# Token mixer, routed experts, feed-forward, gated recurrence and attention on 512 tokens

A Trainium2 kernel in Tile, and a series of changes to it. Each change is traced through the code, then its result is given.

The kernel keeps the 512 token rows in `h` as four tiles of 128 and runs the mixer, the mixture of experts, feed-forward, recurrent and attention stages over them. `dense` multiplies weights split into high and low float32r parts into four PSUM tiles, and `add_h` adds the results to `h`. In `moe`, `columns` and `logits` form the router logits, `choose` picks two experts per token, `place` ranks tokens with matmuls, and 16 pairs of expert blocks run with a runtime loop for overflow blocks. Tile derives the semaphores and grants slots by tag, while `s.after` and `in_order` add issue-order edges between chosen instructions. The PSUM tags that matter in the router are `aux`, `gu` with two slots and `dn` with four.

## The inputs

The reference program's inputs, by name, type and shape:

~~~text
x: float32 [1, 512, 1024]
norm1_g: float32 [1, 1024]
w_in: float32 [1, 1024, 3080]
conv_qk: float32 [1, 4, 1024]
b_igate: float32 [1, 4]
b_fgate: float32 [1, 4]
g_mlstm_out: float32 [1, 512]
g_gmlp_v: float32 [1, 512]
w_spatial: float32 [1, 8, 128, 128]
b_spatial: float32 [1, 8, 128]
g_gmlp_out: float32 [1, 512]
w_out: float32 [1, 1024, 1024]
norm2_g: float32 [1, 1024]
w_router_group: float32 [1, 1024, 4]
b_router_group: float32 [1, 4]
w_router_expert: float32 [1, 1024, 32]
b_router_expert: float32 [1, 32]
w_gate: float32 [1, 32, 1024, 512]
w_up: float32 [1, 32, 1024, 512]
w_down: float32 [1, 32, 512, 1024]
final_g: float32 [1024]
norm_mix_2: float32 [2, 1024]
norm_ffn_2: float32 [2, 1024]
hgrn_w_in_2: float32 [1, 1024, 4096]
hgrn_lb_logits_2: float32 [3, 1024]
hgrn_out_norm_2: float32 [1, 128]
hgrn_w_out_2: float32 [1, 1024, 1024]
attn_w_qkv_2: float32 [1, 1024, 4608]
attn_w_out_2: float32 [1, 1536, 1024]
ffn_w_in_2: float32 [2, 1024, 5632]
ffn_w_down_2: float32 [2, 2816, 1024]
final_norm_2: float32 [1024]
~~~

## The kernel

This version passes the check below. Parts that the changes do not touch are left out, as marked.

~~~python
from contextlib import ExitStack
import math
import numpy as np
import concourse.bass as bass
import concourse.tile as tile
from concourse import mybir
import concourse._compat as _compat
def _warn_once_fixed(msg, *args, **kwargs):
    pass
_compat.warn_once_per_call_stack = _warn_once_fixed
_compat.log.warn_once_per_call_stack = _warn_once_fixed
FT = mybir.dt.float32
FR = mybir.dt.float32r
BF = mybir.dt.bfloat16
I32 = mybir.dt.int32
AF = mybir.ActivationFunctionType
OP = mybir.AluOpType
AX = mybir.AxisListType
ET = mybir.EngineType
PSUM = bass.MemoryType.PSUM
EPS = 1e-6
MAGIC = float(0x5F3759DF)
def unit_list(ws):
    return [(w, u) for w in ws for u in range(2)]
class Kern:
    def __init__(s, tc, a):
        s.tc, s.nc, s.a = tc, tc.nc, a
        s.slot = 0
    def after(s, later, earlier):
        s.tc.add_manual_dep(later.ins, earlier.ins.name,
                            mybir.DependencyInfo(mybir.DependencyClass.NoSync, mybir.DependencyReason.DATA),
                            reason="issue order")
    def rsqrt(s, ss, scale, n, out=None, pool=None):
        v, sm = s.nc.vector, pool or s.small
        m = sm.tile([128, n], FT, name=f"rs_m{n}")
        v.tensor_scalar(m, ss, scale, EPS, op0=OP.mult, op1=OP.add)
        if out is None:
            y = sm.tile([128, n], FT, name=f"rs_y{n}")
# ... lines 39 to 42 left out
        t = sm.tile([128, n], FT, name=f"rs_t{n}")
# ... lines 44 to 64 left out
    def wload(s, src, parts=None, w=None):
# ... lines 66 to 70 left out
        if tag is None:
            w = []
            for i, nm in enumerate(("wH", "wL")):
                t = s.whl.tile([128, 1024], FR, name=nm)
# ... lines 75 to 77 left out
        else:
            pool, tag = tag
            w = pool.tile([128, 2048], FT, name="raw", tag=tag, bufs=1)
# ... lines 81 to 90 left out
    def wgain(s, src):
        pool, tag = s.slots[s.slot % len(s.slots)]
        s.slot += 1
        w = pool.tile([128, 2048], FT, name="raw", tag=tag, bufs=1)
        return s.row_bcast(w[:, 0:1024], src, 1024)
    def part(s, w, k):
        if isinstance(w, list):
            w, k = w[k // 2], k % 2
        return w[:, k * 512:(k + 1) * 512]
    def wsplit(s, w, u, g=None, eng=None, then=None):
        with s.tc.high_priority(offset=s.ahead):
            H = s.whl.tile([128, 1024], FR, name="wH", bufs=s.wbufs)
            L = s.whl.tile([128, 1024], FR, name="wL", bufs=s.wbufs)
# ... lines 104 to 110 left out
    def split_x(s):
        H = s.xp.tile([128, 8, 512], FR, name="xH")
        L = s.xp.tile([128, 8, 512], FR, name="xL")
        return H, L
    def transpose_rows(s, h, i, x, halves=(0, 4)):
        nc = s.nc
        for k in halves:
            ps = s.ps.tile([128, 4, 128], FT, name="aux")
# ... lines 119 to 123 left out
    def row_scales(s, h, rc, i, c=None, then=None, halves=False):
        nc = s.nc
        c = i if c is None else c
        sq = s.junk.tile([128, 1024], BF, name="junk")
        ss = s.small.tile([128, 1], FT, name="ss")
        if halves:
            s2 = s.small.tile([128, 1], FT, name="ss")
            nc.scalar.activation(sq[:, 0:512], h[:, i, 0:512], AF.Square, accum_out=s2)
            r = nc.scalar.activation(sq[:, 512:], h[:, i, 512:], AF.Square, accum_out=ss)
            nc.vector.tensor_add(ss, ss, s2)
        else:
            r = nc.scalar.activation(sq, h[:, i], AF.Square, accum_out=ss)
            if then:
                s.after(r, then)
        s.rsqrt(ss, 1.0 / 1024, 1, out=rc[:, c:c + 1])
        return r
    def finish(s, h, pool, gain, out):
        nc = s.nc
        split = (0, 0, 1024, 512)
        def scale(i):
            o = pool.tile([128, 1024], FT, name="o", bufs=4)
            r = s.small.tile([128, 1], FT, name="r1")
# ... lines 146 to 165 left out
    def spread(s, rc, pool, then=None):
        ps = s.ps.tile([128, 4, 128], FT, name="aux")
        for i in range(4):
            t = s.nc.tensor.transpose(ps[:, i], rc[:, i:i + 1].to_broadcast([128, 128]), s.ident)
            if then:
                s.after(t, then)
        rb = pool.tile([128, 512], FT, name="rb")
        s.nc.scalar.copy(rb, ps.rearrange("p a b -> p (a b)"))
        return rb
    def norm_x(s, h):
        x = s.split_x()
        rc = s.small.tile([128, 4], FT, name="rc", bufs=2)
# ... lines 178 to 183 left out
    def col(s, pool, src, n, name):
        t = pool.tile([128, n], FT, name=name)
        s.nc.scalar.dma_start(t, src)
        return t
    def dense(s, units, act, token_major, ks=None, blocks=False, g=None, order=None, pre=None):
        nc = s.nc
        out = []
        for _ in range(4):
            o = s.pm.tile([128, 512], FT, name="mm")
            out.append(o)
        aH, aL = act
        n = len(units) * 2
        W = dict(pre or {})
        def split(ui):
            if ui not in W:
                w, u = units[ui]
                W[ui] = s.wsplit(w, u, None if g is None else g[:, 2 * ui:2 * ui + 2])
            return W[ui]
        seen = [0] * 4
        s.mms = []
        for k, j in order or [(k, j) for k in range(n) for j in range(4)]:
            H, L = split(k // 2)
# ... lines 206 to 215 left out
            for p, (l, r) in enumerate(ops):
                s.mms.append(nc.tensor.matmul(out[j], l, r, start=(seen[j] == 0 and p == 0),
                                              stop=(seen[j] == n - 1 and p == 2)))
            seen[j] += 1
        return out
    def add_h(s, h, i, n, o, rc=None):
        hs = h[:, i, n * 512:(n + 1) * 512]
        with s.tc.high_priority(offset=s.evac):
            if rc is None:
                s.added = s.nc.vector.tensor_add(hs, o, hs)
            else:
                s.added = s.nc.vector.scalar_tensor_tensor(hs, o, rc[:, i:i + 1], hs, op0=OP.mult, op1=OP.add)
    def out_rows(s, h, w, act, k0=0, rc=None):
        nc = s.nc
        W = [s.wsplit(w, n) for n in range(2)]
        aH, aL = act
        for i in range(4):
            js = slice(i * 128, (i + 1) * 128)
            for n in range(2):
                o = s.pm.tile([128, 512], FT, name="mm")
                H, L = W[n]
# ... lines 237 to 241 left out
    def out_tiles(s, h, ws, act, rc=None):
        W = [[s.wsplit(w, u) for u in range(2)] for w in ws]
        aH, aL = act
        for i in range(4):
            js = slice(i * 128, (i + 1) * 128)
            for n in range(2):
                o = s.pm.tile([128, 512], FT, name="mm")
                for k in range(4):
                    H, L = W[n][k // 2]
# ... lines 251 to 254 left out
    def out_half(s, h, n, w, act, ks, rc=None, tiles=False):
        order = [(k, i) for i in range(4) for k in range(4)] if tiles else None
        o = s.dense(unit_list([w]), act, True, ks=ks, order=order)
        for i in range(4):
            s.add_h(h, i, n, o[i], rc)
    def row_bcast(s, t, src, n):
        s.nc.scalar.dma_start(t, bass.AP(tensor=src.tensor, offset=src.offset, ap=[[0, 128], [1, n]]))
        return t
    def bcast(s, pool, src, n, tag="big", bufs=3):
        t = pool.tile([128, n], FT, name="bc", tag=tag, bufs=bufs)
        return s.row_bcast(t, src, n)
def mixer(s, h, later):
# ... lines 267 to 271 left out
    for i in range(4):
        nc.sync.dma_start(h[:, i], a["x"][i * 128:(i + 1) * 128])
        if i in (0, 3):
            Wv.append(s.wload(a["w_in"][len(Wv)]))
    g1 = s.col(cst, a["norm1_g"], 8, "g1")
    rc = s.small.tile([128, 4], FT, name="rc", bufs=2)
# ... lines 278 to 281 left out
    cv = cst.tile([128, 8, 4], FT, name="cv")
    nc.scalar.dma_start(cv, a["conv"])
    wif = s.wk.tile([128, 8, 128], FT, name="wif", tag="big", bufs=2)
    nc.scalar.dma_start(wif, a["w_if"])
    bif = cst.tile([4, 2], FT, name="bif")
    nc.scalar.dma_start(bif, a["b_if"])
    gv = s.bcast(cst, a["g_gmlp_v"], 512, "gv", 1)
    gy = cst.tile([128, 8], FT, name="gy")
    nc.scalar.dma_start(gy, a["g_y"])
    bs = cst.tile([128, 8], FT, name="bs")
    nc.scalar.dma_start(bs, a["b_sp"])
    wsp = cst.tile([128, 8, 128], FT, name="wsp")
    nc.scalar.dma_start(wsp, a["w_sp"])
    sel = cst.tile([36, 4, 128], FR, name="sel")
# ... lines 296 to 298 left out
    va = cst.tile([128, 4, 4, 130], FT, name="va")
# ... lines 300 to 305 left out
    qk = cst.tile([128, 8, 512], FT, name="qk")
    xp = s.wk.tile([128, 2, 515], FT, name="xpad", tag="big", bufs=2)
    v.memset(xp[:, :, 0:3], 0.0)
    for c in range(2):
        o = s.dense(unit_list([s.wload(a["w_in"][2 * c + 2 + i]) for i in range(2)]), x, False, g=g1)
        for j in range(4):
# ... lines 312 to 314 left out
            acc = s.wk.tile([128, 512], FT, name="t2")
# ... lines 316 to 320 left out
    wH = s.whl.tile([128, 8, 128], FR, name="wH")
    wL = s.whl.tile([128, 8, 128], FR, name="wL")
    for k in range(8):
        s.evac_split(wH[:, k], wL[:, k], wif[:, k], g1[:, k:k + 1])
    gp = s.pm.tile([128, 512], FT, name="mm")
# ... lines 326 to 328 left out
    ir = cst.tile([4, 512], FT, name="ir")
    lf = cst.tile([4, 512], FT, name="lf")
# ... lines 331 to 333 left out
    so = cst.tile([128, 4, 512], FT, name="so")
# ... lines 335 to 337 left out
    ab = s.wk.tile([4, 512], FT, name="row")
    v.tensor_scalar(ab, lf, 0.0, None, op0=OP.min)
    t = s.wk.tile([4, 512], FT, name="row")
# ... lines 341 to 344 left out
    M = cst.tile([4, 512], FT, name="M")
    v.tensor_tensor_scan(M, lf, ir, 0.0, op0=OP.add, op1=OP.max)
    ones = s.wk.tile([4, 512], FT, name="row")
    v.memset(ones, 1.0)
    rowA, colB = [], cst.tile([128, 4, 4], FT, name="colB")
    pc = s.ps.tile([128, 8, 4], FT, name="aux")
    for J in range(4):
        n = 512 - 128 * J
        r = s.wk.tile([4, 512], FT, name="rowA", tag="row")[:, :n]
        v.tensor_tensor_scan(r, ones[:, :n], lf[:, 128 * J:], 0.0, op0=OP.mult, op1=OP.add)
        cb = s.wk.tile([4, 128], FT, name="cb")
        v.tensor_sub(cb, ir[:, 128 * J:128 * J + 128], r[:, 0:128])
        v.tensor_sub(r, r, M[:, 128 * J:])
        rs = cst.tile([36, n], FR, name=f"rowA{J}")
        nc.gpsimd.memset(rs.bitcast(FT), 0.0)
        s.evac_split(rs[0:4], rs[32:36], r)
        nc.tensor.transpose(pc[:, J, :], cb, s.ident[0:4, 0:4])
        nc.tensor.transpose(pc[:, 4 + J, :], M[:, 128 * J:128 * J + 128], s.ident[0:4, 0:4])
        rowA.append(rs)
    v.tensor_copy(colB, pc[:, 0:4])
    eM = cst.tile([128, 4, 4], FT, name="eM")
    nc.scalar.activation(eM, pc[:, 4:8], AF.Exp, scale=-1.0)
    z = so.rearrange("p i (h d) -> p i h d", h=4)
    nq = cst.tile([128, 4, 4], FT, name="nq")
    for hd in range(4):
        PT = []
        for J in range(4):
            n = 512 - 128 * J
            S = s.ps.tile([128, 512], FT, name="aux")
            nc.tensor.matmul(S[:, :n], qk[:, 4 + hd, 128 * J:128 * J + 128], qk[:, hd, 128 * J:], start=True, stop=True)
            R = s.ps.tile([128, 512], FT, name="aux")
            nc.tensor.matmul(R[:, :n], sel[:, hd], rowA[J], start=True, stop=True)
            E = s.wk.tile([128, 512], FT, name="t2")
# ... lines 378 to 380 left out
            pt = s.wk.tile([128, n], FT, name=f"pt{J}")
            v.scalar_tensor_tensor(pt, S[:, :n], 128.0 ** -0.5, E[:, :n], op0=OP.mult, op1=OP.mult)
            PT.append(pt)
        for I0 in (0, 2):
            N = s.ps.tile([128, 2, 130], FT, name="aux")
# ... lines 386 to 391 left out
    vg = cst.tile([128, 4, 512], FT, name="vg")
    o = s.dense(unit_list([s.wload(a["w_in"][8 + i]) for i in range(2)]), x, True, g=g1)
    vss = cst.tile([128, 4], FT, name="vss")
    for i in range(4):
        nc.scalar.activation(vg[:, i], o[i], AF.Gelu_apprx_tanh, scale=rc[:, i:i + 1])
        sq = s.wk.tile([128, 512], FT, name="t2")
# ... lines 398 to 401 left out
    u = cst.tile([128, 4, 512], FT, name="u")
# ... lines 403 to 405 left out
    aq = cst.tile([128, 4, 4], FT, name="aq")
# ... lines 407 to 410 left out
    zss = cst.tile([128, 4, 4], FT, name="zss")
    zz = so
    for i in range(4):
        sq = s.wk.tile([128, 512], FT, name="t2")
# ... lines 415 to 422 left out
    for g in range(8):
        gs = slice(g * 64, (g + 1) * 64)
        mx = s.ps.tile([128, 4, 64], FT, name="aux")
        nc.tensor.matmul(mx, wsp[:, g], vg[:, :, gs], start=True, stop=True)
        v.scalar_tensor_tensor(u[:, :, gs], mx, bs[:, g:g + 1], u[:, :, gs], op0=OP.add, op1=OP.mult)
    gss = cst.tile([128, 4, 8], FT, name="gss")
    for i in range(4):
        sq = s.wk.tile([128, 512], FT, name="t2")
# ... lines 431 to 436 left out
    def y_T(src, k0):
        for e in range(4):
            ps = s.ps.tile([128, 512], FT, name="aux")
            for i in range(4):
                nc.tensor.transpose(ps[:, i * 128:(i + 1) * 128], src[:, i, e * 128:(e + 1) * 128], s.ident)
            s.evac_split(yT[0][:, k0 + e], yT[1][:, k0 + e], ps, gy[:, k0 + e:k0 + e + 1])
    def out_part(k0):
        for n in range(2):
            s.out_half(h, n, s.wload(a["w_out"][(k0 // 4) * 2 + n]), yT, [k0, k0 + 1, k0 + 2, k0 + 3], tiles=(k0 == 4 and n == 1))
# ... lines 446 to 453 left out
    def half(cols):
        return c(w[:, cols].reshape(2, 4, 128, 512).transpose(0, 2, 1, 3).reshape(2, 128, 2048))
# ... lines 456 to 476 left out
NE, CAP, NB = 32, 64, 16
TWICE = 22
def moe_tables(s):
    nc, a, v, rt = s.nc, s.a, s.nc.vector, s.rt
    g2 = s.col(rt, a["norm2_g"], 8, "g2")
    wr = rt.tile([128, 8, 36], FT, name="wr")
    nc.scalar.dma_start(wr, a["w_rt"])
    brt = rt.tile([128, 36], FT, name="brt")
    nc.scalar.dma_start(brt, bass.AP(tensor=a["b_rt"].tensor, offset=a["b_rt"].offset, ap=[[0, 128], [1, 36]]))
    tab = rt.tile([128, 3, 128], FT, name="tab")
    nc.scalar.dma_start(tab, a["moe_tab"])
    io = rt.tile([128, 512], FT, name="io")
    nc.scalar.dma_start(io, a["iota512"])
    order = rt.tile([128, 2, 128], BF, name="order")
    starts = rt.tile([128, 32], BF, name="starts")
    nc.gpsimd.memset(order[:, 1], 1.0)
    nc.gpsimd.tensor_copy(order[:, 0], tab[:, 2])
    nc.gpsimd.tensor_scalar(starts, tab[:, 0, 0:32], 1.0 / 128, None, op0=OP.mult)
    for k in range(8):
        v.tensor_scalar(wr[:, k], wr[:, k], g2[:, k:k + 1], None, op0=OP.mult)
    nc.gpsimd.memset(s.sd, 0.0)
    nc.gpsimd.tensor_copy(s.sd[:, :, 1], tab[:, 1, 0:4])
    nc.gpsimd.tensor_scalar(s.sd[:, :, 5], tab[:, 1, 0:4], -1024.0, None, op0=OP.add)
    return g2, wr, brt, tab, io, order, starts
def moe(s, h, tables, early):
    nc, a, tc = s.nc, s.a, s.tc
    v = nc.vector
    mo, wk, late, sd = s.mo, s.wk, s.late, s.sd
    g2, wr, brt, tab, io, order, starts = tables
    row = tab[:, 0]
    eid, movable, twice = row[:, 32:64], tab[:, 1, 32:64], tab[:, 1, 64:96]
    strict, ones = order[:, 0], order[:, 1]
    def T(name, *shape, p=128, dt=FT):
        t = mo.tile([p, *shape], dt, name=name)
        return t
    def features(other):
        return (late if other else s.rt).tile([128, 8, 128], FT, name="xg", bufs=1)
    first = [s.pm.tile([128, 4, 128], FT, name="gu", bufs=2) for _ in range(2)]
    rc = s.small.tile([128, 4], FT, name="rc", bufs=2)
    def columns(i):
        xt = features(i == 3)
        if i == 3:
            s.row_scales(h, rc, i)
        pt = []
        for k in (0, 4):
            ps = s.ps.tile([128, 4, 128], FT, name="aux")
            for kk in range(4):
                pt.append(nc.tensor.transpose(ps[:, kk, :], h[:, i, (k + kk) * 128:(k + kk + 1) * 128], s.ident))
            if k and i == 3:
                v.tensor_copy(xt[:, 4:8], ps)
            else:
                nc.scalar.copy(xt[:, k:k + 4], ps)
        return xt, pt
    def logits(i, xt):
        pl = s.ps.tile([128, 36], FT, name="aux") if i < 2 else s.pm.tile([128, 36], FT, name="dn", bufs=4)
        mm = [nc.tensor.matmul(pl, xt[:, k], wr[:, k], start=(k == 0), stop=(k == 7)) for k in range(8)]
        if i < 3:
            s.row_scales(h, rc, i)
        return pl, mm
    def in_order(*groups):
        for g, n in zip(groups, groups[1:]):
            for m in n:
                s.after(m, g[-1])
    lg, pen, l1 = T("lg", 4, 36), T("pen", 4, 4), T("l1", 4, 32)
    A = T("A", 4, 32, dt=BF)
    E = T("E", 2, 4, 32)
    gm, m1, m2, sm = T("gm", 4), T("m1", 4), T("m2", 4), T("sm", 3, 4)
    gl = lg[:, :, 0:4]
    def choose(i, pl):
        c = slice(i, i + 1)
        def maximum(x, powers, m, e, f):
            v.tensor_reduce(m[:, c], x, axis=AX.X, op=OP.max)
            v.scalar_tensor_tensor(e, x, m[:, c], powers, op0=OP.is_equal, op1=OP.mult, accum_out=sm[:, f, c])
        def first(out, e, f, op):
            v.tensor_scalar(out, e, 2.0, sm[:, f, c], op0=OP.mult, op1=op)
        l, p = l1[:, i], pen[:, i]
        v.scalar_tensor_tensor(lg[:, i], pl, rc[:, c], brt, op0=OP.mult, op1=OP.add)
        maximum(gl[:, i], row[:, 96:100], gm, p, 0)
        first(p, p, 0, OP.is_le)
        v.scalar_tensor_tensor(l.rearrange("p (g e) -> p g e", g=4), p[:, :, None].to_broadcast([128, 4, 8]), -1e30,
                               lg[:, i, 4:36].rearrange("p (g e) -> p g e", g=4), op0=OP.mult, op1=OP.add)
        for r, m in enumerate((m1, m2)):
            e = E[:, r, i]
            maximum(l, row[:, 64:96], m, e, 1 + r)
            first(e, e, 1 + r, OP.is_gt)
            if r == 0:
                v.scalar_tensor_tensor(l, e, -2e30, l, op0=OP.mult, op1=OP.add)
        return v.tensor_add(A[:, i], E[:, 0, i], E[:, 1, i])
    eg, pg, d, q = T("eg", 4, 4), T("pg", 4), T("d", 4), T("q", 4)
    def weigh(then, ranked):
        s.after(v.tensor_tensor(eg, gl, gm[:, :, None].to_broadcast([128, 4, 4]), op=OP.subtract), then)
        s.after(nc.scalar.activation(eg, eg, AF.Exp), ranked)
        s.after(v.tensor_sub(d, m2, m1), then)
        s.after(nc.scalar.activation(d, d, AF.Exp), ranked)
        s.after(nc.scalar.copy(sd[:, :, 0], rc), ranked)
        def rest(then):
            first = wk.tile([128, 4, 32], FT, name="first", tag="pq", bufs=1)
            v.tensor_tensor(first, E[:, 0], eid[:, None, :].to_broadcast([128, 4, 32]), op=OP.mult)
            v.tensor_reduce(sd[:, :, 2], first, axis=AX.X, op=OP.add)
            s.after(v.tensor_reduce(pg, eg, axis=AX.X, op=OP.add), then)
            v.scalar_tensor_tensor(q, d, 1.0, pg, op0=OP.add, op1=OP.mult)
            v.reciprocal(q, q)
            v.tensor_mul(sd[:, :, 4], q, d)
            v.tensor_sub(sd[:, :, 3], q, sd[:, :, 4])
        return rest
# ... lines 582 to 586 left out
    def onehots():
        return wk.tile([128, 4, 128], FT, name="oh", bufs=2)
    oh = onehots()
    def place(i):
        p = s.pm.tile([128, 2, 32], FT, name="dn", bufs=4)
        for j in range(i + 1):
            t = nc.tensor.matmul(p[:, 0], strict if j == i else ones, A[:, j], start=(j == 0), stop=(j == i))
            s.after(t, s.turned)
        if i == 3:
            for j in range(4):
                nc.tensor.matmul(p[:, 1], ones, A[:, j], start=(j == 0), stop=(j == 3))
        c = nc.scalar.copy(rank[:, i], p[:, 0])
        if i == 3:
            c = nc.scalar.copy(rank[:, 4], p[:, 1])
        for e in range(2):
            r = v.scalar_tensor_tensor(oh[:, i, 64 * e:64 * e + 64], io[:, 0:64], rank[:, i, e:e + 1],
                                       A[:, i, e:e + 1].to_broadcast([128, 64]), op0=OP.is_equal, op1=OP.mult)
        return r, c
    def side_of(oh, then=None):
        ps = s.pm.tile([128, 16], FT, name="dn", bufs=4)
# ... lines 607 to 610 left out
        k = wk.tile([128, 16], FT, name="kept", bufs=3)
        nc.scalar.copy(k, ps)
        return k
    def at_slots(sl, cols, n):
# ... lines 615 to 621 left out
    def in_pair(p):
        return at_slots(sq[:, p // 4], io[:, 128 * (p % 4):128 * (p % 4) + 128], 128)
    def prepare(p, oh, then):
        side = side_of(oh, then)
        at = wk.tile([128, 1], I32, name="at", bufs=2)
# ... lines 627 to 629 left out
        return side
    def pick(i):
        for k in range(8):
            t = nc.tensor.matmul(first[k // 4][:, k % 4], h[:, i, k * 128:(k + 1) * 128], oh[:, i],
                                 start=(i == 0 and k % 4 == 0), stop=(i == 3), skip_group_check=True)
            s.after(t, s.turned)
        s.turned = t
    out = s.mms
    pls, pt, mm = [], [], []
    for i in range(4):
        nc.gpsimd.dma_start(s.rows[i * 128:(i + 1) * 128], h[:, i])
        xt, t = columns(i)
        pt.append(t)
        p, t = logits(i, xt)
        pls.append(p)
        mm.append(t)
    in_order(out[:24], pt[0], out[24:36], mm[0], out[36:42], pt[1], out[42:], mm[1], pt[2], pt[3], mm[2], mm[3])
    s.turned = mm[3][-1]
    choose(0, pls[0])
    for i in range(4):
        placed, ranked = place(i)
        if i < 3:
            choose(i + 1, pls[i + 1])
        pick(i)
    weigh_rest = weigh(placed, ranked)
    def slots(last):
# ... lines 656 to 661 left out
        mv, by = T("mv", 32), T("by", 1)
        v.tensor_scalar(by, e0, -1.0, float(TWICE), op0=OP.mult, op1=OP.add)
        v.scalar_tensor_tensor(mv, twice, fl, hit, op0=OP.mult, op1=OP.subtract)
        v.tensor_scalar(mv, mv, by, -1.0, op0=OP.mult, op1=OP.mult)
        v.tensor_add(mv, eid, mv)
        nb, oe, ob = T("nb", 32), T("oe", 32), T("ob", 32)
        past = wk.tile([128, 32, 512 // CAP - 1], FT, name="past", tag="pq", bufs=1)
# ... lines 669 to 683 left out
        def wide(y):
            return y[:, None].to_broadcast([128, 4, 32])
# ... lines 686 to 690 left out
        q = wk.tile([128, 2, 4, 32], FT, name="pq", tag="pq", bufs=1)
        v.tensor_mul(q, E, t1[:, None].to_broadcast([128, 2, 4, 32]))
        f = wk.tile([128, 2, 4], FT, name="pf", bufs=1)
# ... lines 694 to 706 left out
        def blocks(then):
            b1 = late.tile([128, NB, 32], FT, name="b1", tag="ot", bufs=2)
            b2 = late.tile([128, NB, 32], FT, name="b2", tag="ot", bufs=2)
# ... lines 710 to 717 left out
    def aside(side, m, e):
        ax = wk.tile([128, 3], FT, name="ax", bufs=3)
        v.tensor_copy(ax[:m, 0:2], side[:m, 0:2])
        v.scalar_tensor_tensor(ax[:m, 2:3], side[:m, 2:3], e, side[:m, 3:4], op0=OP.is_equal, op1=OP.mult)
        v.tensor_add(ax[:m, 2:3], ax[:m, 2:3], side[:m, 4:5])
        return ax
    def gains(xg, k, ps, m):
        return v.tensor_tensor(xg[:, k:k + 4, :m], ps[:, :, :m], g2[:, k:k + 4, None].to_broadcast([128, 4, m]), op=OP.mult)
    def turn(x, side, e, odd, between):
        xg = features(odd)
        for k in (0, 4):
            ps = s.ps.tile([128, 4, 128], FT, name="aux")
            then = s.turned
            for kk in range(4):
                s.turned = nc.tensor.transpose(ps[:, kk], x[:, (k + kk) * 128:(k + kk + 1) * 128], s.ident)
                s.after(s.turned, then)
            for kk in range(4):
                nc.scalar.activation(xg[:, k + kk], ps[:, kk], AF.Copy, scale=g2[:, k + kk:k + kk + 1])
            if not k:
                r = between()
        return xg, aside(side, 128, e), r
    def prepare_over(oh, then=None):
        side = side_of(oh, then)
        at = wk.tile([128, 1], I32, name="at", bufs=2)
        v.scalar_tensor_tensor(at, side[:, 5:6], 2.0, tab[:, 1, 110:111], op0=OP.mult, op1=OP.add)
        x = wk.tile([128, 512], FT, name="xo", tag="pq", bufs=1)
# ... lines 744 to 747 left out
    def over_slots(sl):
        return at_slots(sl, io[:, 0:CAP], CAP)
    def turn_over(x, side, e):
        xg = features(False)
        ps = s.ps.tile([128, 4, 128], FT, name="aux")
        then = s.turned
        for k in range(4):
            s.turned = nc.tensor.transpose(ps[:, k], x[:, k * 128:(k + 1) * 128], s.ident)
            s.after(s.turned, then)
        for b in range(2):
            gains(xg, 4 * b, ps[:, :, 64 * b:], CAP)
        return xg, aside(side, CAP, e)
    def hidden(pg_, pu, ax, m, between=None):
        sg = wk.tile([128, 512], FT, name="sg", bufs=1)
# ... lines 762 to 764 left out
        pt = s.ps.tile([128, 4, 128], FT, name="aux")
        for f in range(4):
            s.turned = nc.tensor.transpose(pt[:, f, :m], sg[:m, f * 128:(f + 1) * 128], s.ident[:m, :m])
            if last:
                s.after(s.turned, last)
        hT = late.tile([128, 4, 128], FT, name="hT", bufs=1)
        nc.scalar.copy(hT[:, :, :m], pt[:, :, :m])
        ot = late.tile([128, 512], FR, name="ot", bufs=2)
        v.tensor_scalar(ot[:m], io[:m], ax[:m, 1:2], None, op0=OP.is_equal)
        return hT, ot
    def weighted(y, ax, m):
        yH = late.tile([128, 512], FR, name="yH", bufs=2)
        yL = late.tile([128, 512], FR, name="yL", bufs=2)
        s.evac_split(yH[:m], yL[:m], y, ax[:m, 2:3])
        return yH, yL
    def scatter(n, y, ot, m, then=None, add_then=None):
        for i in range(4):
            pc = s.pm.tile([128, 512], FT, name="dn", bufs=4)
# ... lines 783 to 791 left out
    def flush(n=2, then=None, add_then=None):
        t = then
        for f in pending[:n]:
            t = f(then, add_then)
        del pending[:n]
        return t
    def gate_up():
        return [s.pm.tile([128, 512], FT, name="gu", bufs=2) for _ in range(2)]
    def mlp(cur, W, extra, then, midway):
        gu, gx, room = gate_up(), [None, None], extra and fold_pair(False)
        xg, start = cur[0], s.done is None
        def part(w, hf, k):
            return s.part(W[0][w][hf], k)
        for w in range(2):
            for k in range(8):
                for b, ww in enumerate(W):
                    t = nc.tensor.matmul(gu[w][64 * b:64 * b + 64], xg[:, k, 64 * b:64 * b + 64],
                                         s.part(ww[w][k // 4], k % 4), start=(k == 0), stop=(k == 7))
                    if not k and s.done:
                        s.after(t, s.done)
                midway(w, k, t)
# ... lines 813 to 819 left out
        for n in range(2):
            pd = s.pm.tile([128, 512], FT, name="dn", bufs=4)
            for f in range(4):
                for b, ww in enumerate(W):
                    m = nc.tensor.matmul(pd[64 * b:64 * b + 64], hT[:, f, 64 * b:64 * b + 64], s.part(ww[2][n], f),
                                         start=(f == 0), stop=(f == 3))
                    if not n and not f:
                        s.after(m, mid)
            y.append(weighted(pd, ax, 128))
        s.done = m
        if start:
# ... lines 831 to 837 left out
    def fold_pair(inner):
        if inner:
            return [late.tile([64, 512], FT, name="fold", tag="ot", bufs=2) for _ in range(2)]
        return [s.junk.tile([64, 512], FT, name="fold", tag="junk"), wk.tile([64, 512], FT, name="fold", tag="pq", bufs=1)]
    def fold(ps, t):
        nc.scalar.copy(t, ps[64:128])
        v.tensor_add(t, ps[0:64], t)
        return t
    def half_sums(xg, part, w, t):
        ps = s.pm.tile([128, 512], FT, name="dn", bufs=4)
# ... lines 848 to 852 left out
    def rest(gu, ax, part, inner=False):
        hT, ot = hidden(*gu, ax, CAP, flush)
        room = fold_pair(inner)
        for n in range(2):
            pd = s.pm.tile([128, 512], FT, name="dn", bufs=4)
# ... lines 858 to 862 left out
    def loads(E2):
        W = [([None] * 2, [None] * 2, [None] * 2) for _ in range(2)]
        def load(w, hf, b, e):
            src = a[("w_gate", "w_up", "w_down")[w]][bass.ds(e, 1), hf].rearrange("a p n -> p (a n)")
            W[b][w][hf] = s.wload(src)
        return W, [lambda w=w, hf=hf, b=b, e=e: load(w, hf, b, e)
                   for w in range(3) for hf in range(2) for b, e in enumerate(E2)]
    def overflow_block(it):
        hot = wk.tile([128, NB], FT, name="hot", bufs=1)
        eb = wk.tile([128, 1], FT, name="eb", bufs=1)
        v.scalar_tensor_tensor(hot, row[:, 100:100 + NB], count, ef, op0=OP.is_equal, op1=OP.mult, accum_out=eb)
        v.tensor_scalar(count, count, 1.0, None, op0=OP.add)
        now = wk.tile([128, 2, 4], FT, name="now", bufs=1)
# ... lines 876 to 881 left out
        def part(w, hf, k):
            t = late.tile([128, 512], FR, name="piece", tag=("yH", "yL")[len(pieces) % 2], bufs=2)
            t = t.bitcast(FT)
            pieces.append(t)
            src = a[("w_gate", "w_up", "w_down")[w]][bass.ds(e, 1), hf].rearrange("a p n -> p (a n)")
            nc.sync.dma_start(t, src[:, k * 512:(k + 1) * 512])
            return t
        room = fold_pair(True)
        rest([half_sums(xo, part, w, room[w])[0] for w in range(2)], ao, part, True)
    def expert(j):
        return nc.values_load(ei[0:1, j:j + 1], engines=(ET.SP,), min_val=0, max_val=NE - 1,
                              skip_runtime_bounds_check_because=why)
# ... lines 894 to 902 left out
    with tc.high_priority(offset=400):
        for k, ps in enumerate(first):
            gains(xg, 4 * k, ps, 128)
    ei, ef, places, pairs, blocks, last = slots(placed)
    weigh_rest(last)
    count = T("count", 1)
# ... lines 909 to 913 left out
    for p in range(16):
# ... lines 915 to 919 left out
        if p == 1:
            W = W1
# ... lines 922 to 927 left out
        if p == 15:
            flush()
            nrem = nc.values_load(ei[0:1, NB:NB + 1], min_val=0, max_val=NB - 1, skip_runtime_bounds_check_because=why)
            with tc.For_i(0, nrem, 1) as it:
                overflow_block(it)
        over = 2 * p + 2 == TWICE
        if over:
            oh = over_slots(sq[:, 4])
        elif 0 < p < 14:
            oh = in_pair(p + 2)
        def then():
            if p == 15:
                return None, None
            r = turn(xs[(p + 1) % 2], side, pairs[:, p + 1:p + 2], p % 2 == 0,
                     lambda: prepare(p + 2, oh if p else in_pair(2), s.turned) if p < 14 else None)
            return r, turn_over(*xo, places[0:CAP, TWICE:TWICE + 1]) if over else None
        def midway(w, k, t):
            nonlocal side, oh, xo
# ... lines 946 to 960 left out
def pack_moe(I):
# ... lines 962 to 978 left out
    t[:, 1, 110] = 2048 + np.arange(128) // 64
    t[:, 1, 64 + TWICE] = 1
    t[:, 2] = np.triu(np.ones((128, 128)), 1)
    d["moe_tab"] = t
    d["iota512"] = np.tile(np.arange(512, dtype=np.float32), (128, 1))
    return d
def ffn(s, h, gain, w_in, w_dn):
# ... lines 986 to 988 left out
    def up_chunk(c):
        H = s.hp.tile([128, 4, 512], FR, name="hidH", bufs=2)
        L = s.hp.tile([128, 4, 512], FR, name="hidL", bufs=2)
        n = 4 if c < 5 else 2
        sg = s.hp.tile([128, 4, 512], FT, name="sg", bufs=2)
# ... lines 994 to 1016 left out
    for c in (5, 0, 1, 2, 3, 4):
        cur = up_chunk(c)
        if prev is not None:
            down_chunk(prev[0], prev[1])
        prev = c, cur
    down_chunk(*prev)
def between(s, h, gbc):
# ... lines 1024 to 1032 left out
    r1 = s.small.tile([128, 4], FT, name="rc", bufs=2)
    r2 = s.small.tile([128, 4], FT, name="rc", bufs=2)
# ... lines 1035 to 1041 left out
def hgrn(s, h, gain, x, rc):
    nc, v, a = s.nc, s.nc.vector, s.a
    cst, wk, hp = s.hc, s.wk, s.hp
    lt = cst.tile([128, 3, 8], FT, name="lt")
    nc.scalar.dma_start(lt, a["lb"])
    lm = cst.tile([128, 8], FT, name="lm")
    s.after(v.tensor_tensor(lm, lt[:, 0], lt[:, 1], op=OP.max), s.xdone)
    v.tensor_tensor(lm, lm, lt[:, 2], op=OP.max)
    v.tensor_sub(lt, lt, lm[:, None, :].to_broadcast([128, 3, 8]))
    nc.scalar.activation(lt, lt, AF.Exp)
    ls = cst.tile([128, 8], FT, name="ls")
    v.tensor_add(ls, lt[:, 1], lt[:, 2])
    oml = cst.tile([128, 8], FT, name="oml")
    v.tensor_add(lm, ls, lt[:, 0])
    v.reciprocal(lm, lm)
    lb = cst.tile([128, 8], FT, name="lb")
    v.tensor_mul(lb, lt[:, 0], lm)
    v.tensor_mul(oml, ls, lm)
    og = cst.tile([128, 1], FT, name="og")
    nc.scalar.dma_start(og, a["hgrn_og"])
    cm = cst.tile([128, 512], FT, name="cm")
    nc.scalar.dma_start(cm, a["chunk_mask"])
    lvm = cst.tile([128, 5, 64], I32, name="lvm")
    nc.scalar.dma_start(lvm.bitcast(FT), a["level_mask"])
    dg = cst.tile([128, 64], FT, name="dg")
    nc.scalar.dma_start(dg, a["diag64"])
    pairs, npair = [], [0]
    for i in range(4):
        t = cst.tile([128, 4, 128], FT, name=f"pair{i}")
        nc.gpsimd.memset(t[64:128, :, 0:64], 0.0)
        pairs.append(t)
    def load(c):
        return [s.wload(a["hgrn_w"][2 * c + i]) for i in range(2)]
    def features(u):
# ... lines 1076 to 1082 left out
        if Y:
            yT.append(finish(Y.pop()))
        hd = []
        for j in range(2):
            col = slice(2 * u + j, 2 * u + j + 1)
            b = hp.tile([128, 512], FT, name="b", bufs=4)
            with s.tc.high_priority(offset=s.evac):
                v.tensor_mul(b, o[2 + j], rb)
            kt = hp.tile([128, 512], FT, name="key", bufs=3)
            nc.scalar.activation(kt, b, AF.Sigmoid, scale=-1.0)
            nc.scalar.activation(b, b, AF.Sigmoid)
            v.tensor_scalar(kt, kt, oml[:, col], 1e-37, op0=OP.mult, op1=OP.max)
            hd.append([None, kt, None, b])
        for j in range(2):
            q = hp.tile([128, 512], FT, name="qs", bufs=4)
# ... lines 1098 to 1101 left out
        for j in range(2):
            col = slice(2 * u + j, 2 * u + j + 1)
            q, kt, _, b = hd[j]
            t = wk.tile([128, 512], FT, name="t2", bufs=s.t2)
            nc.scalar.activation(t, b, AF.Ln, bias=lb[:, col], scale=oml[:, col])
            v.tensor_tensor_scan(b, cm, t, 0.0, op0=OP.mult, op1=OP.add)
            ck = hp.tile([128, 512], FT, name="ck", bufs=3)
# ... lines 1109 to 1112 left out
    def values(u):
        o = s.dense(unit_list(load(2 * u + 1)), x, True, g=gain)
        vt = hp.tile([128, 4, 256], FT, name="vt", bufs=2)
        gs = hp.tile([128, 4, 256], FT, name="gs", bufs=2)
# ... lines 1117 to 1121 left out
    def scores(q, k, ck, b):
        A = hp.tile([128, 4, 64], FT, name="A", bufs=2)
        P = pairs[npair[0] % 4]
        npair[0] += 1
        def products(ps, kk, qq):
            for c in range(4):
                for p in range(2):
                    cs = slice(c * 128 + 64 * p, c * 128 + 64 * p + 64)
                    nc.tensor.matmul(ps[64 * p:64 * p + 64, c], kk[:, cs], qq[:, cs], start=True, stop=True)
        ps = s.ps.tile([128, 4, 64], FT, name="aux")
        products(ps, k, q)
        v.tensor_mul(A, ps, dg[:, None, :].to_broadcast([128, 4, 64]))
        for lv, w in enumerate((1, 2, 4, 8, 16, 32, 64)):
            n = 256 // w
            def V(t):
                return t.rearrange("p (n u w) -> p n u w", u=2, w=w)
            D = wk.tile([128, 512], FT, name="D", tag="t2", bufs=s.t2)
# ... lines 1139 to 1143 left out
            ps = s.ps.tile([128, 4, 64], FT, name="aux")
            if w == 32:
# ... lines 1146 to 1150 left out
                for p in range(2):
                    rows = slice(64 * p, 64 * p + 32)
                    nc.scalar.copy(A[rows, :, 32:64], ps[rows, :, 32:64])
            elif w < 32:
                products(ps, D, D)
                v.copy_predicated(A, lvm[:, lv, None, :].to_broadcast([128, 4, 64]), ps)
            else:
                for c in range(4):
                    nc.tensor.matmul(ps[0:64, c], D[:, c * 128:c * 128 + 64], D[:, c * 128 + 64:c * 128 + 128],
                                     start=True, stop=True)
                nc.scalar.copy(P[0:64, :, 64:128], ps[0:64])
                nc.scalar.copy(P[0:64, :, 0:64], A[0:64])
                nc.scalar.copy(P[64:128, :, 64:128], A[64:128])
        b3 = b.rearrange("p (c t) -> p c t", c=4)
        eT = s.small.tile([128, 2], FT, name="eT")
        nc.scalar.activation(eT, b3[:, 1:3, 127], AF.Exp)
        K = wk.tile([128, 6, 128], FT, name="K", bufs=1)
# ... lines 1168 to 1173 left out
        Q = wk.tile([128, 384], FT, name="Q", tag="t2", bufs=s.t2)
        nc.scalar.activation(Q, b[:, 128:512], AF.Exp)
        v.tensor_mul(Q, Q, q[:, 128:512])
        C = hp.tile([128, 6, 128], FT, name="C", bufs=4)
        for p0 in (0, 3):
            ps = s.ps.tile([128, 3, 128], FT, name="aux")
            for p in range(3):
                I = ((1, 2, 3), (2, 3, 3))[p0 // 3][p]
                nc.tensor.matmul(ps[:, p], K[:, p0 + p], Q[:, (I - 1) * 128:I * 128], start=True, stop=True)
            nc.scalar.copy(C[:, p0:p0 + 3], ps)
        return P, C
    blocks = {1: ((0, 0),), 2: ((1, 1), (0, 3)), 3: ((2, 2), (1, 4), (0, 5))}
    def read(j, ABC, vt, gs, ss):
        P, C = ABC
        hs = slice(j * 128, (j + 1) * 128)
        po = s.ps.tile([128, 4, 128], FT, name="aux")
        for I in range(4):
            cross = blocks.get(I, ())
            for n, (J, p) in enumerate(cross):
                nc.tensor.matmul(po[:, I], C[:, p], vt[:, J, hs], start=(n == 0), stop=False)
            nc.tensor.matmul(po[:, I], P[:, I], vt[:, I, hs], start=not cross, stop=True)
        y = hp.tile([128, 4, 128], FT, name="y", bufs=2)
        v.tensor_mul(y, po, gs[:, :, hs])
        sq = s.junk.tile([128, 4, 128], BF, name="sq", tag="junk")
# ... lines 1198 to 1200 left out
    def finish(Y):
        yT = hp.tile([128, 2, 512], FR, name="hyH", bufs=2), hp.tile([128, 2, 512], FR, name="hyL", bufs=2)
        for j in range(2):
            ps = s.ps.tile([128, 4, 128], FT, name="aux")
            for i in range(4):
                nc.tensor.transpose(ps[:, i], Y[j][:, i], s.ident)
            s.evac_split(yT[0][:, j], yT[1][:, j], ps.rearrange("p a b -> p (a b)"), og[:, 0:1])
        return yT
    def out(u, yT):
        s.out_rows(h, s.wload(a["hgrn_wo"][u]), yT)
    Y, yT, rb = [], [], None
    for u in range(4):
        hd = features(u)
        S = [scores(*hd[j]) for j in range(2)]
# ... lines 1215 to 1217 left out
        ss = hp.tile([128, 8], FT, name="ss8", bufs=1)
        Y.append([read(j, S[j], vt, gs, ss) for j in range(2)])
        r = s.rsqrt(ss, 1.0 / 128, 8, pool=hp)
        for j in range(2):
# ... lines 1222 to 1224 left out
def attn(s, h, gain, x, rc):
# ... lines 1226 to 1229 left out
    cs = cst.tile([128, 2, 512], FT, name="cs")
    nc.scalar.dma_start(cs, a["rope"])
    am = cst.tile([128, 4, 128], FT, name="am")
    nc.scalar.dma_start(am, a["attn_mask"])
    sel = cst.tile([36, 4, 128], FR, name="sel")
# ... lines 1235 to 1237 left out
    rp = cst.tile([128, 4], FT, name="rp")
    pt = s.ps.tile([128, 4, 128], FT, name="aux")
# ... lines 1240 to 1242 left out
    def rope(ps, dst):
        t = wk.tile([128, 512], FT, name="t2", bufs=s.t2)
# ... lines 1245 to 1249 left out
    PT = {}
    mx = cst.tile([128, 3, 4, 4], FT, name="mx")
    ls = cst.tile([128, 3, 4, 4], FT, name="ls")
    def weigh(g, j, q, k):
        nk = 2 if g == 0 else 1
        S = wk.tile([128, 4, nk, 128], FT, name="S", tag="big" if g == 0 else "t2", bufs=2 if g == 0 else s.t2)
        if g == 0:
            for n0 in (0, 2):
                ps = s.ps.tile([128, 2, 2, 128], FT, name="aux")
                for n in (n0, n0 + 1):
                    lo = max(n - 1, 0)
                    nc.tensor.matmul(ps[:, n - n0, 1 - (n - lo):], q[:, n * 128:(n + 1) * 128],
                                     k[:, lo * 128:(n + 1) * 128], start=True, stop=True)
                if n0 == 0:
                    v.tensor_add(S[:, 0, 1], ps[:, 0, 1], am[:, 1])
                    v.tensor_add(S[:, 1], ps[:, 1], am[:, 0:2])
                else:
                    v.tensor_tensor(S[:, 2:4], ps, am[:, None, 0:2].to_broadcast([128, 2, 2, 128]), op=OP.add)
        else:
            ps = s.ps.tile([128, 4, 128], FT, name="aux")
            q4 = q.rearrange("p (u r) -> p r u", r=4)
            k4 = k.rearrange("p (u r) -> p r u", r=4)
            for r in range(4):
                nc.tensor.matmul(ps[:, r], q4[:, r], k4[:, r], start=True, stop=True)
            m = am[:, 1 if g == 1 else 2, None, :].to_broadcast([128, 4, 128])
            v.tensor_tensor(S[:, :, 0], ps, m, op=OP.add)
        if g == 0:
            v.tensor_reduce(mx[:, g, 0:1, j], S[:, 0:1, 1], axis=AX.X, op=OP.max)
            v.tensor_reduce(mx[:, g, 1:4, j], S[:, 1:4].rearrange("p n a b -> p n (a b)"), axis=AX.X, op=OP.max)
        else:
            v.tensor_reduce(mx[:, g, :, j], S[:, :, 0], axis=AX.X, op=OP.max)
        nm = s.small.tile([128, 4], FT, name="nm")
        v.tensor_scalar(nm, mx[:, g, :, j], -sc, None, op0=OP.mult)
        for n in range(4):
            a0 = nk - 1 if n == 0 else 0
            nc.scalar.activation(S[:, n, a0:], S[:, n, a0:], AF.Exp, bias=nm[:, n:n + 1], scale=sc,
                                 accum_out=ls[:, g, n, j:j + 1])
        return S
    def turn(g, j, S):
        nk = 2 if g == 0 else 1
        for e in range(nk):
            ps = s.ps.tile([128, 4, 128], FT, name="aux")
# ... lines 1292 to 1294 left out
            t = hp.tile([128, 4, 128], FT, name="PT", tag="s2", bufs=s.s2)
            nc.scalar.copy(t[:, n0:], ps[:, n0:])
            PT[g, j, e] = t
    for g in range(3):
        qk = []
        for kind in range(2):
            i0 = (kind * 3 + g) * 2
            o = s.dense(unit_list([s.wload(a["attn_w"][i0 + i]) for i in range(2)]), x, False, g=gain)
            for j in range(4):
                t = hp.tile([128, 512], FT, name="qk", tag="s2", bufs=s.s2)
# ... lines 1305 to 1308 left out
        for j in range(5):
            S = weigh(g, j, qk[j], qk[4 + j]) if j < 4 else None
# ... lines 1311 to 1314 left out
    for st, src in (("m", mx), ("l", ls)):
        for g in range(3):
            ps = s.ps.tile([128, 512], FT, name="aux")
            for n in range(4):
                nc.tensor.transpose(ps[0:4, n * 128:(n + 1) * 128], src[:, g, n], s.ident)
            t = hp.tile([4, 512], FT, name="row", tag="s2", bufs=s.s2)
# ... lines 1321 to 1325 left out
    M = hp.tile([4, 512], FT, name="rowM", tag="s2", bufs=s.s2)
# ... lines 1327 to 1335 left out
    for g in range(3):
        v.tensor_mul(rows["m", g], rows["m", g], M)
        t = hp.tile([36, 512], FR, name="row", tag="s2", bufs=s.s2)
# ... lines 1339 to 1341 left out
    V = []
    for g in range(3):
# ... lines 1344 to 1347 left out
        for i in range(4):
            t = hp.tile([128, 512], FT, name="vt", tag="s2", bufs=s.s2)
# ... lines 1350 to 1352 left out
    for g in range(3):
# ... lines 1354 to 1356 left out
        elif g == 2:
            oT = hp.tile([128, 4, 512], FR, name="oH"), hp.tile([128, 4, 512], FR, name="oL")
        g0 = 4 if g == 1 else 0
        for j in range(4):
            pb = s.ps.tile([128, 512], FT, name="aux")
            nc.tensor.matmul(pb, sel[:, j], rows["w", g], start=True, stop=True)
            bc = wk.tile([128, 512], FT, name="t2", bufs=s.t2)
            nc.scalar.copy(bc, pb)
            po = s.ps.tile([128, 4, 128], FT, name="aux")
# ... lines 1366 to 1384 left out
    def half(w):
        return w.reshape(2, 4, 128, 512).transpose(0, 2, 1, 3).reshape(2, 128, 2048)
    def out(w):
        return w.reshape(4, 128, 2, 512).transpose(2, 1, 0, 3).reshape(2, 128, 2048)
    def rows(w):
        return w.reshape(2, 128, 2, 512).transpose(1, 2, 0, 3).reshape(1, 128, 2048)
# ... lines 1391 to 1436 left out
def build(tc, a, out):
# ... lines 1438 to 1442 left out
    with ExitStack() as top:
        def pool(c, name, bufs=1, **kw):
            return c.enter_context(tc.tile_pool(name=name, bufs=bufs, reuse_waits="tile", **kw))
# ... lines 1446 to 1451 left out
        h = cst.tile([128, 4, 1024], FT, name="h")
        s.sd = cst.tile([128, 4, 16], FT, name="sd")
        dram = pool(top, "dram", space=bass.MemoryType.DRAM)
        s.rows = dram.tile([512, 1024], FT, name="rows")
        s.ident = cst.tile([128, 128], FT, name="ident")
        nc.scalar.dma_start(s.ident, a["ident"])
        gn = cst.tile([128, 5, 8], FT, name="gn")
        def tables():
            nc.scalar.dma_start(gn, a["norms"])
            nc.vector.tensor_mul(gn[:, 0], gn[:, 0], gn[:, 4])
            return moe_tables(s)
# ... lines 1463 to 1488 left out
                def presplit(i, then=None):
                    s.ahead = 0
                    s.pre[i] = s.wsplit(*unit_list(s.first)[i], gn[:, 0, 2 * i:2 * i + 2], None if i else nc.gpsimd, then)
                    s.ahead = 300
# ... lines 1493 to 1514 left out
def pack(inputs):
    I = {k: np.asarray(v) for k, v in inputs.items()}
    d = {"x": np.ascontiguousarray(I["x"][0]), "ident": np.eye(128, dtype=np.float32)}
    d.update(pack_mixer(I))
    d.update(pack_moe(I))
    d.update(pack_blk2(I))
    return d
def kernel(**inputs):
# ... lines 1523 to 1526 left out
    for name, x in pack(inputs).items():
        x = np.ascontiguousarray(x)
        arrays[f"in_{name}_dram"] = x
        args[name] = nc.dram_tensor(f"in_{name}_dram", x.shape, mybir.dt.from_np(x.dtype), kind="ExternalInput").ap()
    out = nc.dram_tensor("out_0_dram", (512, 1024), FT, kind="ExternalOutput").ap()
# ... lines 1532 to 1536 left out
~~~

## The check

Each version is built for the chip and then run in the instruction-level simulator with its race detector on. The run must end, and the outputs must be finite and agree with the reference within bounds. A version can fail by a data race (a PSUM bank conflict among them), a semaphore race, a deadlock, NaN or inf, wrong values, a read of memory that it has not written, or a refusal by the build. The simulator fills memory that was never written with NaN and refuses most reads of bytes that still belong to an earlier tile. Tile gives a tile its slot at its first write; tiles of one tag take their slots in the order in which the code first writes them, while other ready work may be reordered; a deadlock over slots is found when the kernel is built.

## Change 1, to the kernel above

This one passes the check and is taken as given; some later changes start from it.

~~~diff
--- before.py
+++ after.py
@@ -475,7 +475,7 @@
     d["sel36"] = e
     return d
 NE, CAP, NB = 32, 64, 16
-TWICE = 22
+TWICE = 12
 def moe_tables(s):
     nc, a, v, rt = s.nc, s.a, s.nc.vector, s.rt
     g2 = s.col(rt, a["norm2_g"], 8, "g2")
@@ -529,7 +529,14 @@
         return xt, pt
     def logits(i, xt):
         pl = s.ps.tile([128, 36], FT, name="aux") if i < 2 else s.pm.tile([128, 36], FT, name="dn", bufs=4)
-        mm = [nc.tensor.matmul(pl, xt[:, k], wr[:, k], start=(k == 0), stop=(k == 7)) for k in range(8)]
+        if i == 2:
+            lt = s.pm.tile([36, 128], FT, name="dn", bufs=4)
+            mm = [nc.tensor.matmul(lt, wr[:, k], xt[:, k], start=(k == 0), stop=(k == 7)) for k in range(8)]
+            lc = wk.tile([36, 128], FT, name="lc", tag="pq", bufs=1)
+            nc.scalar.copy(lc, lt)
+            mm.append(nc.tensor.transpose(pl, lc, s.ident[0:36, 0:36]))
+        else:
+            mm = [nc.tensor.matmul(pl, xt[:, k], wr[:, k], start=(k == 0), stop=(k == 7)) for k in range(8)]
         if i < 3:
             s.row_scales(h, rc, i)
         return pl, mm
@@ -643,14 +650,18 @@
         p, t = logits(i, xt)
         pls.append(p)
         mm.append(t)
-    in_order(out[:24], pt[0], out[24:36], mm[0], out[36:42], pt[1], out[42:], mm[1], pt[2], pt[3], mm[2], mm[3])
+    in_order(out[:24], pt[0], out[24:36], mm[0], pt[1][:4], out[36:42], pt[1][4:], out[42:], mm[1], pt[2], pt[3], mm[2], mm[3])
     s.turned = mm[3][-1]
     choose(0, pls[0])
-    for i in range(4):
-        placed, ranked = place(i)
-        if i < 3:
-            choose(i + 1, pls[i + 1])
+    choose(1, pls[1])
+    choose(2, pls[2])
+    for i in (0, 2):
+        place(i)
+        placed, ranked = place(i + 1)
+        if not i:
+            choose(3, pls[3])
         pick(i)
+        pick(i + 1)
     weigh_rest = weigh(placed, ranked)
     def slots(last):
         cn = rank[:, 4]
@@ -925,7 +936,7 @@
             W, l_ = loads(E2)
             for l in l_:
                 l()
-        if p == 15:
+        if p == 13:
             flush()
             nrem = nc.values_load(ei[0:1, NB:NB + 1], min_val=0, max_val=NB - 1, skip_runtime_bounds_check_because=why)
             with tc.For_i(0, nrem, 1) as it:
~~~

## Change 2, on top of change 1

~~~diff
--- before.py
+++ after.py
@@ -650,11 +650,11 @@
         p, t = logits(i, xt)
         pls.append(p)
         mm.append(t)
-    in_order(out[:24], pt[0], out[24:36], mm[0], pt[1][:4], out[36:42], pt[1][4:], out[42:], mm[1], pt[2], pt[3], mm[2], mm[3])
+    in_order(out[:24], pt[0], out[24:36], mm[0], pt[1][:4], out[36:42], pt[1][4:], out[42:], mm[1], pt[2], pt[3], mm[2][:8], mm[3][:4], mm[2][8:],
+             mm[3][4:])
     s.turned = mm[3][-1]
     choose(0, pls[0])
     choose(1, pls[1])
-    choose(2, pls[2])
     for i in (0, 2):
         place(i)
         placed, ranked = place(i + 1)
~~~

The change puts row tile 2's final logits transpose between the fourth and fifth of `mm[3]`'s matmuls, and removes the line `choose(2, pls[2])`. Two things are to be checked: whether the first writes of `pls[2]` and `pls[3]` under tag `dn` can follow both the code's order and `in_order`, and whether every column of `A` and `E` is written before `place` and `slots` read it.

Under `dn` the code first writes `lt` in `mm[2][:8]`, then `pls[2]` by the transpose `mm[2][8]`, then `pls[3]` by `mm[3][0]`. Tile therefore lets `pls[3]` be written only after `pls[2]`. But `in_order` now puts `mm[3][:4]` before `mm[2][8:]`, and `s.after(m, g[-1])` makes `mm[2][8]` follow `mm[3][3]`. `mm[3][3]` needs the slot of `pls[3]`, which waits for the first write of `pls[2]`, which waits for `mm[3][3]`. The circle closes although three of the four slots were never taken.

`s.turned = mm[3][-1]` then never issues, nor does any `pick` matmul behind it, so `first` stays empty. The expert weights in `raw`, one slot per tag at `bufs=1`, are never consumed, and later loads wait for those slots for ever.

At the other place, no line writes `A[:, 2]` or row tile 2 of `E`, yet `place(2)` reads `A[:, j]` up to 2. That second fault is a read of memory that was not written, which would show when the kernel runs; the deadlock is met first, when the kernel is built.

Verdict: it deadlocks.

Result: the version deadlocked.

~~~text
DeadlockException: Deadlock detected!
Tile raw_2442 (needed by I-2443, InstDMACopy from kernel.py::89) is waiting for a slot of tag 'm0' of pool 'raw2' (bufs=1); all of that tag's slots are held by raw_2187.
Tile raw_2444 (needed by I-2445, InstDMACopy from kernel.py::89) is waiting for a slot of tag 'm1' of pool 'raw2' (bufs=1); all of that tag's slots are held by raw_2189.
Tile raw_2446 (needed by I-2447, InstDMACopy from kernel.py::89) is waiting for a slot of tag 'm2' of pool 'raw2' (bufs=1); all of that tag's slots are held by raw_2191.
Tile raw_2448 (needed by I-2449, InstDMACopy from kernel.py::89) is waiting for a slot of tag 'm3' of pool 'raw2' (bufs=1); all of that tag's slots are held by raw_2193.
[cut]
~~~

## Change 3, on top of change 1

~~~diff
--- before.py
+++ after.py
@@ -654,11 +654,11 @@
     s.turned = mm[3][-1]
     choose(0, pls[0])
     choose(1, pls[1])
-    choose(2, pls[2])
     for i in (0, 2):
         place(i)
         placed, ranked = place(i + 1)
         if not i:
+            choose(2, pls[2])
             choose(3, pls[3])
         pick(i)
         pick(i + 1)
~~~

The change moves `choose(2, pls[2])` from before the placement loop to just after `place(0)` and `place(1)`, ahead of `choose(3, pls[3])`. Two things are to be checked: whether the four `dn` slots can hold `pls[2]`, `pls[3]` and the tiles of `place(0)` and `place(1)` together, and whether `A[:, 2]` is written before `place(2)` and `place(3)` read it.

The first writes under `dn` run `lt`, `pls[2]`, `pls[3]`, `p` of `place(0)`, `p` of `place(1)`: five tiles for four slots. `lt` has one reader, `nc.scalar.copy(lc, lt)`, and the transpose that first writes `pls[2]` reads `lc`. The slot of `lt` is thus released before `pls[2]` is written. `pls[2]`, `pls[3]` and the two `place` tiles then fill exactly four slots, and no fifth is asked for before `choose(2, pls[2])`. That call reads `pls[2]`, `rc` and `brt` without waiting for a later `dn` tile, so it frees a slot for `place(2)`.

`choose` ends in `v.tensor_add(A[:, i], E[:, 0, i], E[:, 1, i])`. In the first pass, `place(0)` reads `A[:, 0]` and `place(1)` reads `A[:, 0]` and `A[:, 1]`; neither touches column 2. Columns 2 and 3 are written next under `if not i:`. `place(2)` and `place(3)` run in the second pass, so Tile traces their reads after those writes and orders them.

Verdict: it passes the check.

Result: the version passed the check.

## Change 4, to the kernel above

~~~diff
--- before.py
+++ after.py
@@ -643,7 +643,7 @@
         p, t = logits(i, xt)
         pls.append(p)
         mm.append(t)
-    in_order(out[:24], pt[0], out[24:36], mm[0], out[36:42], pt[1], out[42:], mm[1], pt[2], pt[3], mm[2], mm[3])
+    in_order(out[:24], pt[0], out[24:36], mm[0], pt[1], out[36:42], mm[1], out[42:], pt[2], pt[3], mm[2], mm[3])
     s.turned = mm[3][-1]
     choose(0, pls[0])
     for i in range(4):
~~~

The change moves the transposes `pt[1]` ahead of `out[36:42]` and the logit matmuls `mm[1]` ahead of `out[42:]` in the issue order. Two things are to be checked: whether everything added to `h[:, 1]` comes from matmuls issued before `pt[1]`, and whether the `aux` slots and the single `xg` slot that `pt[1]` and `mm[1]` need are released without waiting on any matmul of `out[36:]`.

In the tile-ordered `dense`, `order` runs four `k` for each row tile with three matmuls each, so 12 entries of `out` belong to one tile. Row tile 1 is `out[12:24]`, row tile 3 is `out[36:]`. `in_order` puts `out[:24]` ahead of `pt[0]`, and `pt[1]` comes later still. The other additions to `h[:, 1]` come from earlier `dense` calls, which no group holds back. The reads of `pt[1]` therefore need no matmul placed behind them.

The `aux` tiles come as two `ps` of `columns(0)`, `pls[0]`, two `ps` of `columns(1)`, `pls[1]`. Each `ps` is released by its copy into `xt`. The single `xg` slot passes to row tile 1 once `mm[0]` has read it, and `mm[0]` precedes `pt[1]`. `pls[0]` is released by the first operation of `choose(0)`, but neither `pt[1]` nor `mm[1]` needs its slot: the two `ps` of `columns(1)` and `pls[1]` can use the other `aux` slot in turn, and `pt[2]`, the next to ask for one, comes after `out[42:]`.

Verdict: it passes the check.

Result: the version passed the check.
